# A change to a kernel

A Trainium2 kernel in raw Bass. Each change is traced through the code before it is run; then its result is given, and at the end why.

## The inputs

From the reference program:

~~~python
D_MODEL = 1024
BATCH = 1
SEQ = 512
DEPTH = 2
DEC_BATCH = 8
DEC_SEQ = 1
PAST_LEN = 1024
PAGE_SIZE = 128
N_MIXERS = 2
N_CONV_LAYERS = (DEPTH + 1) // 2
N_ATTN_LAYERS = DEPTH // 2
SC_WIDTH = 3
GROUPS = ((128, 1), (512, 4), (2048, 16))
N_GROUPS = len(GROUPS)
H_SLOT = 8
HEAD_DIM = 64
ATTN_WIDTH = H_SLOT * HEAD_DIM
QKV_WIDTH = N_GROUPS * 3 * ATTN_WIDTH
N_BUCKETS = 32
MAX_DISTANCE = 2048
QB = 128
D_FF = 2816
FFN_CONV_WIDTH = 3
EPS = 1e-6
SCALE = HEAD_DIM ** -0.5
NEG = -1e30
kernel_name = 'hybrid_shortconv_dilated_swa_convffn_step'
_drawn_inputs = setup_inputs
def setup_inputs(seed: int = 0) -> dict:
    key = jax.random.key(seed)
    ks = jax.random.split(key, 24)
    def nrm(k, shape, scale):
        return scale * jax.random.normal(k, shape, jnp.float32)
    buf = [min(win, PAST_LEN) for win, _ in GROUPS]
    return {
        'x_prompt': nrm(ks[0], (BATCH, SEQ, D_MODEL), 1.0),
        'x_sample': nrm(ks[1], (DEC_BATCH, DEC_SEQ, D_MODEL), 1.0),
        'state_sc_conv': nrm(ks[2], (N_CONV_LAYERS, DEC_BATCH, SC_WIDTH - 1, D_MODEL), 1.0),
        'cache_kv_d1': nrm(ks[3], (N_ATTN_LAYERS, DEC_BATCH, buf[0], 2, H_SLOT, HEAD_DIM), 1.0),
        'cache_kv_d4': nrm(ks[4], (N_ATTN_LAYERS, DEC_BATCH, buf[1], 2, H_SLOT, HEAD_DIM), 1.0),
        'cache_kv_d16': nrm(ks[5], (N_ATTN_LAYERS, DEC_BATCH, buf[2], 2, H_SLOT, HEAD_DIM), 1.0),
        'state_ffn_conv': nrm(ks[6], (DEPTH, DEC_BATCH, FFN_CONV_WIDTH - 1, D_FF), 1.0),
        'norm_mix': 1.0 + nrm(ks[7], (DEPTH, D_MODEL), 0.02),
        'norm_ffn': 1.0 + nrm(ks[8], (DEPTH, D_MODEL), 0.02),
        'sc_w_in': nrm(ks[9], (N_CONV_LAYERS, D_MODEL, 3 * D_MODEL), D_MODEL ** -0.5),
        'sc_conv_w': nrm(ks[10], (N_CONV_LAYERS, SC_WIDTH, D_MODEL), SC_WIDTH ** -0.5),
        'sc_w_out': nrm(ks[11], (N_CONV_LAYERS, D_MODEL, D_MODEL), D_MODEL ** -0.5),
        'attn_w_qkv': nrm(ks[12], (N_ATTN_LAYERS, D_MODEL, QKV_WIDTH), D_MODEL ** -0.5),
        'attn_q_norm': 1.0 + nrm(ks[13], (N_ATTN_LAYERS, HEAD_DIM), 0.02),
        'attn_k_norm': 1.0 + nrm(ks[14], (N_ATTN_LAYERS, HEAD_DIM), 0.02),
        'attn_w_out': nrm(ks[15], (N_ATTN_LAYERS, ATTN_WIDTH, D_MODEL), ATTN_WIDTH ** -0.5),
        'rel_bias': nrm(ks[16], (N_BUCKETS, N_GROUPS * H_SLOT), 0.5),
        'ffn_w_gate': nrm(ks[17], (DEPTH, D_MODEL, D_FF), D_MODEL ** -0.5),
        'ffn_w_up': nrm(ks[18], (DEPTH, D_MODEL, D_FF), D_MODEL ** -0.5),
        'ffn_conv_w': nrm(ks[19], (DEPTH, FFN_CONV_WIDTH, D_FF), FFN_CONV_WIDTH ** -0.5),
        'ffn_conv_b': nrm(ks[20], (DEPTH, D_FF), 0.02),
        'ffn_w_down': nrm(ks[21], (DEPTH, D_FF, D_MODEL), D_FF ** -0.5),
    }
def setup_inputs(seed=0):
    import zlib
    import numpy as np
    out = dict(_drawn_inputs(seed))
    spreads = {}
    factors = {'attn_q_norm': 8.0, 'attn_k_norm': 4.128, 'ffn_conv_b': 5.049}
    for name, (base, spread) in spreads.items():
        noise = np.random.default_rng([zlib.crc32(name.encode()), seed]).standard_normal(out[name].shape)
        drawn = base * np.exp(spread * noise) if base else spread * noise
        out[name] = __import__('jax').numpy.asarray(drawn.astype(out[name].dtype))
    for name, factor in factors.items():
        out[name] = (out[name] * factor).astype(out[name].dtype)
    return out
~~~

## The kernel

This version passes the check below. Parts that the changes do not touch are left out, as marked.

~~~python
import math
from contextlib import ExitStack
import numpy as np
import concourse.bass as bass
from concourse import mybir
F32 = mybir.dt.float32
F32R = mybir.dt.float32r
ALU = mybir.AluOpType
ACT = mybir.ActivationFunctionType
AX_X = mybir.AxisListType.X
P = 128
D = 1024
DK = D // P
SEQ = 512
NS = 8
HALF = 260
HP = SEQ // 2
# ... lines 18 to 35 left out
BIG = 3.0e38
EPS = 1e-6
SCALE = DH ** -0.5
NCLS = 4
CW = SEQ + 2 + 3 * NS
CO = CW - 2
# ... lines 42 to 45 left out
PC_MIX, PC_FFN, PC_SCW = 0, 2 * DK, 4 * DK
PC_L = (7 * DK, 7 * DK + 4 * FK)
NPC = 7 * DK + 8 * FK
# ... lines 49 to 54 left out
def bias_onehot():
    t = np.zeros((NB + 1, VW), np.float32)
    for g, off, n, top in ((0, 0, V0, SEQ - 1), (1, V0, 256, P - 1), (2, V0 + 256, 256, P - 1)):
        step = (1, 1, NCLS)[g]
# ... lines 59 to 91 left out
        self.eng, self.sem, self.base = eng, sem, 0
# ... lines 93 to 102 left out
def build(nc, x_prompt, x_sample, state_sc, cache1, cache4, cache16, state_ffn, norm_mix, norm_ffn, sc_w_in,
# ... lines 104 to 110 left out
    new_rows = nc.dram_tensor("new_rows", (NP_, 3, NG, NS, P), F32, kind="Internal").ap()
    bias_tab = nc.dram_tensor("bias_tab", (H, P, TBW), F32, kind="Internal").ap()
    with ExitStack() as ctx:
        def sb(name, shape, dt=F32):
            return ctx.enter_context(nc.sbuf_tensor(name, shape, dt))
        def sem(name):
            return ctx.enter_context(nc.semaphore(name))
        x = sb("x", [P, DK, 2, HALF])
        with ExitStack() as same:
            hh = same.enter_context(nc.sbuf_tensor("hh", [P, DK, 2, HALF], F32R))
            hl = same.enter_context(nc.sbuf_tensor("hl", [P, DK, 2, HALF], F32R))
        held = sb("held", [P, 2 * DK * 2 * HALF])
        r = sb("r", [P, 2, HALF])
        ssq = sb("ssq", [P, 2, HALF])
        wraw = sb("wraw", [P, 4, DK, P])
        wh = [sb(f"wh{s}", [P, DK, P], F32R) for s in range(2)]
        wl = [sb(f"wl{s}", [P, DK, P], F32R) for s in range(2)]
        u = sb("u", [P, CW])
        cv = sb("cv", [P, CO])
        sv = sb("sv", [P, CO])
        sq = sv[:, 0:2 * HALF].rearrange("p (h n) -> p h n", h=2)
        y32 = sb("y32", [P, 2, HALF])
        t1 = sb("t1", [P, 2, HALF])
        params = sb("params", [P, NPC])
# ... lines 135 to 138 left out
        ident = sb("ident", [P, P])
        rms_ones = sb("rms_ones", [P, P])
        head_ones = sb("head_ones", [P, P])
        gq = sb("gq", [P, 2])
        small = sb("small", [P, 16])
        ACTB = 2 * FK * 2 * HALF
        with ExitStack() as same:
            yh_r = same.enter_context(nc.sbuf_tensor("yh", [P, FK, 2, HALF], F32R))[:]
            yl_r = same.enter_context(nc.sbuf_tensor("yl", [P, FK, 2, HALF], F32R))[:]
# ... lines 148 to 150 left out
        pos = [NYT * 2 * HALF]
        def attn(cols):
            o = pos[0]
            if o < FK * 2 * HALF < o + cols:
                o = (FK + NYT) * 2 * HALF
# ... lines 156 to 158 left out
        TT = SEQ + NS
# ... lines 160 to 163 left out
        pt_g0 = [attn(SEQ) for _ in range(2)]
        pos[0] = (FK + NYT) * 2 * HALF
        kv_tok = attn(2 * NG * 4 * 2 * P).rearrange("p (u g t k d) -> p u g t k d", u=2, g=NG, t=4, k=2)
        tb = attn(2 * TBW).rearrange("p (j n) -> p j n", j=2)
        lg = [attn(6 * P) for _ in range(2)]
        pt_g12 = newh_tok[:]
        o32 = t1
        skv = sb("skv", [P, 3, NS, P])
        samp = sb("samp", [P, 3 * NG, NS])
        row_q = sb("row_q", [NG * NS, P])
        row_kv = sb("row_kv", [2 * NG * NS, P])
        rb = sb("rb", [NB + 1, NG * H])
        acc = ctx.enter_context(nc.psum_tensor("acc", [P, 2, 2, 512], F32))
        M = ctx.enter_context(nc.psum_tensor("M", [P, 2, 512], F32))
        N = ctx.enter_context(nc.psum_tensor("N", [P, 2, 512], F32))
        chunk_loaded = [sem(f"chunk_loaded{s}") for s in range(4)]
        hi_done = sem("hi_done")
        split_done = sem("split_done")
        chunk_used = sem("chunk_used")
        acc_free = sem("acc_free")
# ... lines 184 to 189 stand in the diff
        xs_arrived = sem("xs_arrived")
        gain_rows_in = sem("gain_rows_in")
        rows_in = sem("rows_in")
        gains_in = sem("gains_in")
        rb_in = sem("rb_in")
        pool_set = sem("pool_set")
        setup_t = sem("setup_t")
        params_ready = sem("params_ready")
        gain_ready = sem("gain_ready")
        xt_ready = sem("xt_ready")
        x_ready = sem("x_ready")
        h_ready = sem("h_ready")
        sq_ready = sem("sq_ready")
        hl_ready = sem("hl_ready")
        ssq_ready = sem("ssq_ready")
# ... lines 205 to 222 left out
        qsq_ready = sem("qsq_ready")
# ... lines 224 to 278 left out
        S_IN, S_OUT, S_GU0, S_DN0, S_QKV, S_WO, S_GU1, S_DN1 = stages
# ... lines 280 to 286 left out
        SLOT = NS * P
        def free_slot(i):
            o = 6 * P + i * SLOT
            return held[:, o:o + SLOT].rearrange("p (b d) -> p b d", b=NS)
# ... lines 291 to 296 left out
        W = 2 * NS
        sl, lt = u[0:W, 2:2 + NSC], u[:, 2 + NSC:2 + NSC + NG * W].rearrange("p (g m) -> p g m", g=NG)
        se, pts = cv[0:W, 0:NSC], cv[:, NSC:NSC + NG * W].rearrange("p (g m) -> p g m", g=NG)
        hots = y32[0:NB].rearrange("p h n -> p (h n)")[:, 0:NSC + 2]
        rbs = newh[0:NB, 0:NG * NP_ * W].rearrange("p (g q b h) -> p g q b h", g=NG, q=NP_, b=NS)
        B0, B1 = acc[:, 1, 0], acc[:, 1, 1]
        OUT = slice(2 * P, 3 * P)
        wo_h = yh_r[:, NYT:NYT + 2].rearrange("p f h n -> p (f h n)")[:, 0:DK * P].rearrange("p (m n) -> p m n", m=DK)
        wo_l = yl_r[:, NYT:NYT + 2].rearrange("p f h n -> p (f h n)")[:, 0:DK * P].rearrange("p (m n) -> p m n", m=DK)
        o = (NYT + 2) * 2 * HALF
        wo_raw = big[:, o:o + DK * P].rearrange("p (m n) -> p m n", m=DK)
        xin = big[:, 0:4 * D].rearrange("p (t n) -> p t n", t=4)
        xs_in = big[0:NS, 4 * D:5 * D]
        mix_rows = big[0:2 * DK, 10 * D:10 * D + P]
        rows = big[:, 5 * D:5 * D + 10 * P].rearrange("p (t n) -> p t n", t=10)
        hotb = big[0:NB + 1, 5 * D + 10 * P:5 * D + 10 * P + VW]
        vec_sb_t = big[0:H, 8 * D:8 * D + VW]
        ytok = big[:, 0:4 * D].rearrange("p (s n) -> p s n", s=4)
        xs_c = big[:, 4 * D:4 * D + DK * NS].rearrange("p (k n) -> p k n", k=DK)
# ... lines 316 to 321 stand in the diff
        @block.sync
        def _(sp):
            def load(st, it, c, w, k0, k1, col):
                g = st.chunk(it, c)
                sp.wait_ge(split_done, g + 1)
                sp.dma_start(wraw[:, c % 4, 0:k1 - k0, :], w[:, k0:k1, bass.ds(col, P)]) \
                    .then_inc(chunk_loaded[c % 4], 16)
            w = kmajor(sc_w_in[0])
            def load_in(it, c):
                load(S_IN, it, c, w, 0, DK, it * (4 * P) + (c % 3) * D + (c // 3) * P)
            x_tok = x_prompt[0].rearrange("(t p) n -> p t n", p=P)
            for i in range(4):
                s = slice(i * D // 4, (i + 1) * D // 4)
                sp.dma_start(xin[:, :, s], x_tok[:, :, s]).then_inc(x_in[i], 16)
                if i == 0:
# ... lines 337 to 460 left out
            for cc in range(9 * NP_):
# ... lines 462 to 471 left out
                if c == 8:
                    if p == 0:
                        sp.wait_ge(tab_out, 48)
                        sp.wait_ge(chunk_used, S_QKV.chunk0 + 1)
# ... lines 476 to 486 left out
            sp.wait_ge(chunk_used, S_QKV.chunk0 + 9 * NP_)
# ... lines 488 to 516 left out
        def _(pool):
            pool.memset(ident[:], 0.0).then_inc(pool_set, 1)
            pool.memset(rms_ones[:], 1.0 / D).then_inc(pool_set, 1)
            pool.memset(head_ones[:], 0.0).then_inc(pool_set, 1)
            pool.wait_ge(pool_set, 3)
            pool.affine_select(out=ident[:], in_=ident[:], compare_op=ALU.not_equal, fill=1.0, base=0,
                               pattern=[[-1, P]], channel_multiplier=1).then_inc(pool_set, 1)
            for i in range(2):
                pool.wait_ge(pool_set, 4 + i)
                s = slice(i * DH, i * DH + DH)
                pool.memset(head_ones[s, s], 1.0 / DH).then_inc(pool_set, 1)
# ... lines 528 to 531 left out
            with pool.Fori(0, NS) as b:
                n = 0
                for g, rows, pieces, desc in plan:
                    for i in range(pieces):
                        pool.wait_ge(chunk_used, b * 24 + (8 + 5 * n))
# ... lines 537 to 542 left out
            pool.wait_ge(copied, 16 * NS * 5)
# ... lines 544 to 552 left out
        def prompt(a):
            return a[:, :, 0:HP]
        def sample(a):
            return a[:, :, HP:HALF]
# ... lines 557 to 569 left out
        def _(act):
            ch = Chain(act, act_chain)
            act.dma_start(mix_rows, norm_mix.rearrange("l (k p) -> (l k) p", p=P)).then_inc(mix_rows_in, 16)
# ... lines 573 to 577 left out
            def split_hi(st, it, c):
                k = split_tiles(st, it, c)
                act.wait_ge(chunk_loaded[c % 4], st.loads(it, c))
                nc.scalar.activation(wh[c % 2][:, 0:k], wraw[:, c % 4, 0:k], ACT.Copy).then_inc(hi_done, 1)
            def step(st, it, c, last=False):
                g = st.chunk(it, c)
                act.wait_ge(chunk_used, g + 1)
                if last and c >= st.per_body - 2:
                    return
                for di, cc in ahead(st, c):
                    split_hi(st, it + di, cc)
            def gained(norm, m, n):
                act.wait_ge(x_ready, n + 1)
                c = GAIN[norm]
                if norm != 3:
                    act.wait_ge(ssq_ready, n + 1)
                nc.scalar.activation(hh[:, bass.ds(m, 1)], x[:, bass.ds(m, 1)], ACT.Copy,
                                     scale=params[:, bass.ds(m + c, 1)]).then_inc(h_ready, 1)
                if norm == 3:
                    act.wait_ge(ssq_ready, n + 1)
                nc.scalar.activation(sq, x[:, bass.ds(m, 1)].rearrange("p o h n -> p (o h) n"),
                                     ACT.Square).then_inc(sq_ready, 1)
            def rms(norm):
                act.wait_ge(ms_ready, 2 * norm + 2)
                ch.after(nc.scalar.activation(r[:], r[:], ACT.Ln))
                nc.scalar.activation(r[:], r[:], ACT.Exp, scale=-0.5).then_inc(r_ready, 1)
            def conv_act(v, f, hist, keep, nk, wcol, bcol):
                act.wait_ge(conv_done, v + 1)
                act.wait_ge(rows_kept, v + 1)
                ch.after(nc.scalar.activation(u_rows[:, :, 0:2],
                                              hist[:, :, bass.ds(f, 1)].rearrange("p (b w) o -> p b (w o)", w=2),
                                              ACT.Copy))
                act.wait_ge(u_ready, v + 1)
                if bcol is None:
                    nc.scalar.activation(cv[:], u[:, 0:CO], ACT.Copy,
                                         scale=params[:, bass.ds(f + wcol, 1)]).then_inc(c0_ready, 1)
                else:
                    nc.scalar.activation(cv[:], u[:, 0:CO], ACT.Identity, bias=params[:, bass.ds(f + bcol, 1)],
                                         scale=params[:, bass.ds(f + wcol, 1)]).then_inc(c0_ready, 1)
                k = newh[:, 0:18 * nk].rearrange("p (x f) -> p x f", f=nk)[:, :, bass.ds(f, 1)]
                nc.scalar.activation(k[:, 0:16].rearrange("p (b w) o -> p b (w o)", w=2), u_rows[:, :, 1:3], ACT.Copy)
                nc.scalar.activation(k[:, 16:18].rearrange("p w o -> p (w o)"), u[:, SEQ:SEQ + 2],
                                     ACT.Copy).then_inc(rows_kept, 1)
            def y_hi(n, slot):
                act.wait_ge(y_ready, n + 1)
                nc.scalar.activation(yh_r[:, bass.ds(slot, 1)].rearrange("p o h n -> p (o h) n"), y32[:],
# ... lines 624 to 644 stand in the diff
                for c in range(3):
                    if v or c:
                        step(S_IN, it, 3 * j + c)
                if v == 0:
                    act.wait_ge(params_ready, 2)
                conv_act(v, v, hist_sc, newh, DK, PC_SCW, None)
                y_hi(v, v)
            ch.end()
            def ffn(layer, gu, dn, norm, v0, y0, x0, next_norm):
                nc.scalar.preload_act_table(ACT.Silu)
                pc = PC_L[layer]
                def gates(it, opened):
                    ch.begin(it, 2)
                    for i in range(2):
                        f = it * 2 + i
                        if i or not opened:
                            step(gu, it, 2 * i)
                        conv_act(f + v0, f, hist_ffn[:, layer], newh, FK, pc, pc + 3 * FK)
                        act.wait_ge(conv_done, f + (v0 + 2))
                        nc.scalar.activation(sv[:], cv[:], ACT.Silu).then_inc(silu_ready, 1)
                        step(gu, it, 2 * i + 1)
# ... lines 666 to 672 left out
                def down(it, last):
                    for c in range(12):
                        step(dn, it, c, last)
# ... lines 676 to 702 left out
            for c in range(8):
                it = c // 4
                step(S_OUT, it, c % 4)
# ... lines 706 to 722 left out
            def scale_unit(n):
                act.wait_ge(inv_sum, n + 1)
                nc.scalar.activation(lg[1], lg[1], ACT.Copy, scale=small[:, 11:12]).then_inc(p_ready1, 1)
            def pt_copies(n, bank):
                act.wait_ge(pt_ready, 2 * n + 1)
                nc.scalar.activation(pt_g0[0], bank[:, 0, :], ACT.Copy).then_inc(pt_kept, 1)
                act.wait_ge(pt_ready, 2 * n + 2)
                nc.scalar.activation(pt_g12, B1, ACT.Copy).then_inc(pt_kept, 1)
                nc.scalar.activation(pt_g0[1], bank[:, 1, :], ACT.Copy).then_inc(pt_kept, 1)
            def head_rms(q):
# ... lines 733 to 736 left out
                nc.scalar.activation(inv, inv, ACT.Exp, scale=-0.5).then_inc(inv_ready, 1)
            def squares(q):
                act.wait_ge(qk_ready, q + 1)
                nc.scalar.activation(sq, qk_t[:, q % 2, :].rearrange("p (h n) -> p h n", h=2),
                                     ACT.Square).then_inc(qsq_ready, 1)
            def keep_kv(p, g):
# ... lines 743 to 745 left out
                nc.scalar.activation(kv_tok[:, p % 2, g].rearrange("p t k d -> p k t d"),
                                     N[:].rearrange("p k (t d) -> p k t d", t=4), ACT.Copy).then_inc(kv_kept, 1)
            def keep_queries(ps, bank):
# ... lines 749 to 751 left out
                nc.scalar.activation(row_q[:], bank[0:NG * NS, 0:P], ACT.Copy).then_inc(rowq_kept, 1)
            def pair_y(pair):
                act.wait_ge(o_kept, pair * NCLS + NCLS)
                dst = yh_r[:, pair, :, 0:HP]
                nc.scalar.activation(dst, o32[:].rearrange("p h n -> p (h n)")[:, 0:SEQ]
                                     .rearrange("p (h n) -> p h n", h=2), ACT.Copy).then_inc(yh_ready, 1)
# ... lines 758 to 802 left out
            for j in range(NCLS):
# ... lines 804 to 811 left out
                if j == 2:
                    act.wait_ge(wo3_in, 16)
                    nc.scalar.activation(wo_h, wo_raw, ACT.Copy).then_inc(wo3_hi, 1)
            pair_y(p)
            sample_y(p, M[:, 1])
# ... lines 817 to 819 left out
            step(S_GU1, 0, 0)
# ... lines 821 to 824 left out
            for i in (0, 1, 3, 5, None, 7):
                if i is None:
                    act.wait_ge(fin_ts, 1)
                    nc.scalar.activation(ys_tok[:, 0:D // 2], M[0:NS, 0, :], ACT.Copy).then_inc(fin_act, 1)
                else:
                    t, h2 = i % 4, i // 4
                    act.wait_ge(fin_t, i + 1)
                    nc.scalar.activation(ytok[:, t, h2 * D // 2:(h2 + 1) * D // 2], piece_bank(i),
                                         ACT.Copy).then_inc(fin_act, 1)
        @block.vector
        def _(dve):
            V = nc.vector
            ch = Chain(dve, dve_chain)
            def split_lo(st, it, c):
                dve.wait_ge(hi_done, st.chunk(it, c) + 1)
                k = split_tiles(st, it, c)
                V.tensor_tensor(wl[c % 2][:, 0:k], wraw[:, c % 4, 0:k], wh[c % 2][:, 0:k].bitcast(F32),
                                ALU.subtract).then_inc(split_done, 1)
            def splits(st, it, c, last=False):
                if last and c >= st.per_body - 2:
                    return
                for di, cc in ahead(st, c):
                    split_lo(st, it + di, cc)
            def gained(norm, m, n, last=False):
                hm = hh[:, bass.ds(m, 1)].rearrange("p o h n -> p (o h) n").bitcast(F32)
                xm = x[:, bass.ds(m, 1)].rearrange("p o h n -> p (o h) n")
                dve.wait_ge(h_ready, n + 1)
                V.scalar_tensor_tensor(out=hl[:, bass.ds(m, 1)].rearrange("p o h n -> p (o h) n"), in0=xm,
                                       scalar=params[:, bass.ds(m + GAIN[norm], 1)], in1=hm,
                                       op0=ALU.mult, op1=ALU.subtract).then_inc(hl_ready, 1)
                dve.wait_ge(sq_ready, n + 1)
                dve.wait_ge(ssq_ready, n + 1)
                V.tensor_tensor(ssq[:], ssq[:], sq, ALU.add).then_inc(ssq_ready, 1)
            def rms(norm):
                dve.wait_ge(ms_ready, 2 * norm + 1)
                V.tensor_scalar(r[:], N[:, :, 0:HALF], EPS, None, ALU.add).then_inc(ms_ready, 1)
                if norm == 3:
                    splits(S_GU1, 0, 0)
                ch.after(V.memset(ssq[:], 0.0))
                dve.wait_ge(r_ready, norm + 1)
            def residual(st, it, c, par, m, n):
                xm = x[:, bass.ds(m, 1)].rearrange("p o h n -> p (o h) n")
                dve.wait_ge(chunk_used, st.chunk(it, c) + 1)
                V.tensor_tensor(xm, acc[:, par, :, 0:HALF], xm, ALU.add).then_inc(x_ready, 1)
                dve.wait_ge(x_ready, n + 1)
                dve.sem_inc(acc_free, 1)
            def taps(v, f, w1, w2):
                dve.wait_ge(c0_ready, v + 1)
                ch.after(V.scalar_tensor_tensor(out=cv[:], in0=u[:, 1:1 + CO], scalar=params[:, bass.ds(f + w1, 1)],
                                                in1=cv[:], op0=ALU.mult, op1=ALU.add))
                V.scalar_tensor_tensor(out=cv[:], in0=u[:, 2:2 + CO], scalar=params[:, bass.ds(f + w2, 1)],
                                       in1=cv[:], op0=ALU.mult, op1=ALU.add).then_inc(conv_done, 1)
            def y_lo(n, slot):
                dve.wait_ge(yh_ready, n + 1)
                V.tensor_tensor(yl_r[:, bass.ds(slot, 1)].rearrange("p o h n -> p (o h) n"), y32[:],
                                yh[:, bass.ds(slot, 1)].rearrange("p o h n -> p (o h) n"),
                                ALU.subtract).then_inc(yl_ready, 1)
                dve.wait_ge(yl_ready, n + 1)
            V.memset(small[:, 0:1], 0.0).then_inc(split_done, 4)
            V.memset(small[:, 7:8], EPS).then_inc(conv_done, 1)
            V.memset(u[:, 0:2], 0.0).then_inc(rows_kept, 1)
            V.memset(rb[NB:NB + 1, :], 1.0).then_inc(gain_ready, 1)
# ... lines 887 to 919 stand in the diff
                it, j = v // 4, v % 4
                for c, dst in enumerate((bb[:], cc_[:], xx)):
                    k = 3 * j + c
                    dve.wait_ge(chunk_used, S_IN.chunk(it, k) + 1)
                    src = M if v == 0 and c == 2 else acc[:, k % 2]
                    V.tensor_tensor(dst, src[:, :, 0:HALF], r[:], ALU.mult).then_inc(acc_free, 1)
# ... lines 926 to 932 stand in the diff
                        V.tensor_copy(hist_ffn[:, 0].rearrange("p x f -> p (x f)"), N[:, 1, 0:16 * FK]) \
                            .then_inc(params_ready, 1)
                dve.wait_ge(acc_free, S_IN.tile(it, 3 * j + 2) + 3)
                dve.wait_ge(rows_kept, v + 1)
                V.tensor_tensor(u_prompt, prompt(cc_), prompt(xx), ALU.mult)
                V.tensor_tensor(u_new, sample(cc_), sample(xx), ALU.mult).then_inc(u_ready, 1)
                dve.wait_ge(u_ready, v + 1)
                taps(v, v, PC_SCW + DK, PC_SCW + 2 * DK)
                dve.wait_ge(conv_done, v + 2)
                ch.after(V.tensor_tensor(prompt(y32), prompt(bb), conv_prompt(cv), ALU.mult))
                ch.after(V.tensor_tensor(sample(y32), sample(bb), conv_rows(cv), ALU.mult))
# ... lines 944 to 950 stand in the diff
            dve.wait_ge(gains_in, 64)
            V.tensor_scalar(gq[:, 0:1], gq[:, 0:1], SCALE, None, ALU.mult).then_inc(gain_ready, 1)
            def rows_flush(n):
                dve.wait_ge(rows_t, n + 1)
                if n == 0:
                    V.tensor_copy(newh_tok[:, 0:P], N[:, 1, 0:P])
                    V.tensor_copy(newh_tok[0:16, P:2 * P], N[0:16, 1, P:2 * P]).then_inc(rows_tok, 1)
                else:
                    dve.wait_ge(out_done, 16 * (2 if n == 1 else 7 + 2 * NG))
                    nt = 18 * FK // 4
                    V.tensor_copy(newh_tok[0:nt, :], N[0:nt, 1, :]).then_inc(rows_tok, 1)
            for m in range(DK):
                it, c = m // 4, m % 4
                residual(S_OUT, it, c, c % 2, m, m + DK)
                splits(S_OUT, it, c)
                gained(1, m, m + DK)
                if m == 1:
                    rows_flush(0)
                    dve.wait_ge(vec_mm, 1)
                    V.tensor_copy(vec_sb_t[:, 0:1024], M[0:H].rearrange("p h n -> p (h n)"))
                    V.tensor_copy(vec_sb_t[:, 1024:1536], N[0:H, 0, :]).then_inc(vec_sb, 1)
# ... lines 972 to 974 left out
            def ffn(layer, gu, dn, v0, x0, next_norm, rows_n):
                pc = PC_L[layer]
                def gates(it, opened):
                    ch.begin(it, 6)
                    for i in range(2):
                        f = it * 2 + i
                        dve.wait_ge(chunk_used, gu.chunk(it, 2 * i) + 1)
                        dve.wait_ge(rows_kept, f + (v0 + 1))
                        V.tensor_tensor(u_prompt, acc[:, 0, :, 0:HP], prompt(r), ALU.mult)
                        V.tensor_tensor(u_new, acc[:, 0, :, HP:HALF], sample(r), ALU.mult).then_inc(u_ready, 1)
                        dve.wait_ge(u_ready, f + (v0 + 1))
                        dve.sem_inc(acc_free, 1)
                        if i or not opened:
                            splits(gu, it, 2 * i)
                        taps(f + v0, f, pc + FK, pc + 2 * FK)
                        dve.wait_ge(silu_ready, f + (layer * FK + 1))
                        V.tensor_tensor(prompt(t1), conv_prompt(sv), prompt(r), ALU.mult)
                        ch.after(V.tensor_tensor(sample(t1), conv_rows(sv), sample(r), ALU.mult))
                        dve.wait_ge(chunk_used, gu.chunk(it, 2 * i + 1) + 1)
                        ch.after(V.tensor_tensor(y32[:], acc[:, 1, :, 0:HALF], t1[:], ALU.mult))
                        dve.sem_inc(acc_free, 1)
                        dve.sem_inc(y_ready, 1)
                        splits(gu, it, 2 * i + 1)
# ... lines 998 to 1004 left out
                def down(it, last):
                    for c in range(12):
                        if c % 3 < 2:
                            dve.wait_ge(chunk_used, dn.chunk(it, c) + 1)
                            splits(dn, it, c, last)
                        else:
                            m = it * 4 + c // 3
                            residual(dn, it, c, (c // 3) % 2, m, m + x0)
                            splits(dn, it, c, last)
# ... lines 1014 to 1029 left out
            def unit_max(n, h2):
# ... lines 1031 to 1033 left out
                ch.after(V.tensor_tensor_reduce(out=lg[h2][:, 0:SEQ], in0=M[:, h2, :], in1=tb[:, h2, b0:b0 + SEQ],
                                                scale=-1.0, scalar=BIG, op0=ALU.add, op1=ALU.min,
# ... lines 1036 to 1040 left out
            def unit_scale(n):
                dve.wait_ge(e_ready, 2 * n + 1)
                ch.after(V.reciprocal(small[:, 3:4], small[:, 2:3]))
                V.tensor_scalar(lg[0], lg[0], small[:, 3:4], None, ALU.mult).then_inc(p_ready0, 1)
# ... lines 1045 to 1049 left out
            def tile_out(cc):
                p, c = divmod(cc, 9)
                g = c // 3
                dve.wait_ge(chunk_used, S_QKV.chunk(0, cc) + 1)
# ... lines 1054 to 1079 left out
            def normalise(p, i):
# ... lines 1081 to 1093 left out
                V.scalar_tensor_tensor(out=new_row(p, isk, g), in0=qk_t[:, q % 2, SEQ:TT], scalar=gq[:, isk:isk + 1],
                                       in1=iv[:, SEQ:TT], op0=ALU.mult, op1=ALU.mult).then_inc(norm_ready, 1)
            def keep_rows(ps):
# ... lines 1097 to 1099 left out
                V.tensor_copy(row_kv[:], B0[0:2 * NG * NS, OUT]).then_inc(row_kept, 1)
            def pair_y(pair):
                dve.wait_ge(yh_ready, pair + (DK + FK + 1))
                V.tensor_tensor(yl_r[:, pair, :, 0:HP], o32[:].rearrange("p h n -> p (h n)")[:, 0:SEQ]
                                .rearrange("p (h n) -> p h n", h=2), yh[:, pair, :, 0:HP],
                                ALU.subtract).then_inc(yl_ready, 1)
            def key_products(ps, g):
# ... lines 1107 to 1115 left out
                V.tensor_tensor(k, k, squery(ps, g)[0:SK[g]], ALU.mult).then_inc(samp_prod, 1)
            def key_sums(ps, g):
                dve.wait_ge(samp_prod, 3 * ps + g + 1)
                k = skey(ps, g)[0:SK[g]].rearrange("p b (h d) -> p (b h) d", h=2)
                V.tensor_reduce(out=lt[0:SK[g], g, :], in_=k, axis=AX_X, op=ALU.add).then_inc(samp_lt, 1)
# ... lines 1121 to 1124 left out
            def sample_norm(ps):
                dve.wait_ge(samp_e, ps + 1)
                ch.after(V.reciprocal(small[0:W, 5:6], small[0:W, 5:6]))
                V.tensor_scalar(se, se, small[0:W, 5:6], None, ALU.mult).then_inc(samp_p, 1)
# ... lines 1129 to 1133 left out
            def sample_y(ps, bank):
                dve.wait_ge(ys_hi, ps + 1)
                for h2 in range(2):
                    s = slice(h2 * DH, h2 * DH + DH)
                    last = V.tensor_tensor(yl_r[s, ps, :, HP:HALF],
# ... lines 1139 to 1187 left out
            def part_residual(m):
                xm = x[:, m]
                dve.wait_ge(chunk_used, S_WO.chunk(0, m) + 1)
                V.tensor_tensor(xm, acc[:, 0, :, 0:HALF], xm, ALU.add).then_inc(acc_free, 1)
# ... lines 1192 to 1198 left out
            for j in range(NCLS):
# ... lines 1200 to 1207 left out
                if j == 3:
# ... lines 1209 to 1211 left out
                    V.tensor_tensor(wo_l, wo_raw, wo_h.bitcast(F32), ALU.subtract).then_inc(wo3_lo, 1)
                if j:
                    unit_o(n - 1, N[:, 1])
                splits(S_WO, 0, 2 * j)
# ... lines 1216 to 1218 left out
                if j == 3:
                    sample_pts(p, M[:, 0])
                splits(S_WO, 0, 2 * j + 1)
# ... lines 1222 to 1224 left out
            unit_o(n0 + 3, N[:, 1])
            pair_y(p)
            sample_y(p, M[:, 1])
            def last_residual(m):
# ... lines 1229 to 1231 left out
                V.tensor_tensor(x[:, m], (M, N)[m % 2][:, :, 0:HALF], x[:, m], ALU.add).then_inc(x_ready, 1)
# ... lines 1233 to 1241 left out
            for j in range(2):
                last = V.tensor_copy(xs_c[:, :, j * HS:(j + 1) * HS], x[:, :, j, HP:HALF])
            last.then_inc(fin_xs, 1)
            for i in (2, 4, None, 6):
                if i is None:
                    dve.wait_ge(fin_ts, 1)
                    V.tensor_copy(ys_tok[:, D // 2:D], M[0:NS, 1, :]).then_inc(fin_dve, 1)
# ... lines 1249 to 1253 left out
        def _(pe):
            T = nc.tensor
            def transpose(out, in_):
                k = in_.shape[0]
                return T.transpose(out, in_, ident[0:k, 0:k])
            def products(st, it, c, par, nk, xh, xl, k0, first, last, inserts=None, free_d=2):
                g = st.chunk(it, c)
                pe.wait_ge(split_done, g + 5)
                for k in range(nk):
                    if inserts and k in inserts:
                        inserts[k]()
                    for n, (w, a) in enumerate(((wh, xh), (wh, xl), (wl, xh))):
                        for h2 in range(2):
                            ins = T.matmul(acc[:, par, h2, 0:HALF], w[c % 2][:, k, :], a[:, k0 + k, h2, :],
                                           start=(first and k == 0 and n == 0),
                                           stop=(last and k == nk - 1 and n == 2))
                ins.then_inc(chunk_used, 1)
            def free_acc(st, it, t, d=2):
                pe.wait_ge(acc_free, st.tile(it, t) + (3 - d))
            def mean_square(norm):
                pe.wait_ge(ssq_ready, (norm + 1) * DK + 1)
                for h2 in range(2):
                    ins = T.matmul(N[:, h2, 0:HALF], rms_ones[:], ssq[:, h2, :], start=True, stop=True)
                ins.then_inc(ms_ready, 1)
            def first_chunk(norm):
                def at(k):
                    pe.wait_ge(hl_ready, norm * DK + k + 1)
                    if k == DK - 1:
                        mean_square(norm)
                return {k: (lambda k=k: at(k)) for k in range(DK)}
            def k_step(dst, c, k, xh, xl, first, last):
                for n, (w, a) in enumerate(((wh, xh), (wh, xl), (wl, xh))):
                    for h2 in range(2):
# ... lines 1287 to 1332 stand in the diff
                    transpose(N[:, 0, 8 * FK + P:8 * FK + P + 5 * DK], rows[0:5 * DK, 0, :])
                    for i in range(2):
                        transpose(N[:, 0, i * 4 * FK:(i + 1) * 4 * FK], rows[0:4 * FK, 1 + i, :])
                    transpose(N[:, 0, 8 * FK:8 * FK + P], rows[:, 3, :])
                    for j in range(3):
                        n = min(P, 16 * FK - j * P)
                        ins = transpose(N[:, 1, j * P:j * P + n], rows[0:n, 4 + j, :])
                    ins.then_inc(setup_t, 1)
                ins = k_step(M, 0, k, hh, hl, k == 0, k == DK - 1)
            ins.then_inc(chunk_used, 1)
            def state_rows():
                pe.wait_ge(params_ready, 2)
                for j in range(3):
                    n = min(P, 16 * FK - j * P)
                    ins = transpose(N[:, 1, j * P:j * P + n], rows[0:n, 7 + j, :])
                ins.then_inc(setup_t, 1)
            for c in range(3, 12):
                free_acc(S_IN, 0, c)
                products(S_IN, 0, c, c % 2, DK, hh, hl, 0, True, True, {4: state_rows} if c == 3 else None)
            for c in range(12):
                free_acc(S_IN, 1, c)
                products(S_IN, 1, c, c % 2, DK, hh, hl, 0, True, True)
            pe.wait_ge(yl_ready, DK - 1)
            for c in range(2):
                free_acc(S_OUT, 0, c)
                pe.wait_ge(split_done, S_OUT.chunk(0, c) + 5)
                for k in range(DK - 1):
                    k_step(acc[:, c], c, k, yh_r, yl_r, k == 0, False)
            pe.wait_ge(yl_ready, DK)
            for c in range(2):
                k_step(acc[:, c], c, DK - 1, yh_r, yl_r, False, True).then_inc(chunk_used, 1)
            pe.wait_ge(rows_kept, DK + 1)
            pe.wait_ge(params_ready, 3)
            transpose(N[:, 1, 0:P], newh[:, 0:P])
            transpose(N[0:16, 1, P:2 * P], newh[:, P:P + 16]).then_inc(rows_t, 1)
            pe.wait_ge(rb_in, 32)
            pe.wait_ge(gain_ready, 1)
            for g, lo, out in ((0, 0, M[0:H, 0, :]), (0, 512, M[0:H, 1, :]),
                               (1, V0, N[0:H, 0, 0:256]), (2, V0 + 256, N[0:H, 0, 256:512])):
                w = out.shape[-1]
                ins = T.matmul(out, rb[:, g * H:(g + 1) * H], hotb[:, lo:lo + w], start=True, stop=True)
# ... lines 1374 to 1382 left out
            def ffn(layer, gu, dn, y0, norm):
                for c in range(4) if norm is not None else (2, 3):
                    free_acc(gu, 0, c)
                    products(gu, 0, c, c % 2, DK, hh, hl, 0, True, True, first_chunk(norm) if c == 0 else None)
                with pe.Fori(1, FK // 2) as it:
                    for c in range(4):
                        free_acc(gu, it, c)
                        products(gu, it, c, c % 2, DK, hh, hl, 0, True, True)
                pe.wait_ge(rows_kept, DK + (layer + 1) * FK + 1)
                nt = 18 * FK // 4
                for j in range(4):
                    ins = transpose(N[0:nt, 1, j * P:(j + 1) * P], newh[:, j * nt:(j + 1) * nt])
# ... lines 1395 to 1475 left out
            def query_row_transpose(ps):
                pe.wait_ge(norm_ready, 6 * ps + 5)
                transpose(M[0:NG * NS, 0, 0:P], samp[:, 0:NG].rearrange("p t b -> p (t b)")).then_inc(rowq_t, 1)
            def row_transpose(ps):
                transpose(B0[0:2 * NG * NS, OUT], samp[:, NG:3 * NG].rearrange("p t b -> p (t b)")).then_inc(row_t, 1)
# ... lines 1481 to 1595 left out
            pe.wait_ge(split_done, S_GU1.chunk(0, 0) + 5)
            for m in range(DK):
# ... lines 1598 to 1604 left out
                if m >= 2:
                    pe.wait_ge(hl_ready, m + (3 * DK - 1))
                    k_step(acc[:, 0], 0, m - 2, hh, hl, m == 2, False)
                if m == 5:
                    free_acc(S_GU1, 0, 1)
                    pe.wait_ge(split_done, S_GU1.chunk(0, 1) + 5)
                if m >= 5:
                    k_step(acc[:, 1], 1, m - 5, hh, hl, m == 5, False)
            pe.wait_ge(hl_ready, 4 * DK - 1)
            k_step(acc[:, 0], 0, DK - 2, hh, hl, False, False)
            pe.wait_ge(hl_ready, 4 * DK)
            k_step(acc[:, 0], 0, DK - 1, hh, hl, False, True).then_inc(chunk_used, 1)
# ... lines 1617 to 1619 left out
            ins.then_inc(chunk_used, 1)
# ... lines 1621 to 1659 left out
~~~

## The check

Each version is built for the chip and then run in the instruction-level simulator with its race detector on. The run must end, and the outputs must be finite and agree with the reference within bounds. A version can fail by a data race, a semaphore race, a deadlock, NaN or inf, wrong values, a read of memory that it has not written, or a refusal by the build. The simulator fills memory that was never written with NaN and refuses most reads of bytes that still belong to an earlier tile. The race detector takes semaphore waits and drains, with what follows from them, as order. Queue order serves between TensorE's matmuls and transposes, except in the row-tile case below; on another engine it does not order a compute instruction's write after an earlier compute instruction's read, whatever the distance. It also counts as data races, when nothing orders them, two engines on one PSUM bank and 32-partition quadrant, reads included; two matmuls from different row tiles of one tiling mode into one bank and quadrant; and two Pool instructions in which different Q7 cores both read or both write the same 16 partitions, the cores being counted from each operand's start partition. A wait on an engine's compute instruction covers its earlier compute instructions. Most reads of SBUF or PSUM bytes last written under another tensor's name are refused, padding included.

## Change 1, to the kernel above

~~~diff
--- before.py
+++ after.py
@@ -184,6 +184,9 @@
         dve_chain = sem("dve_chain")
         act_chain = sem("act_chain")
         x_in = [sem(f"x_in{i}") for i in range(4)]
+        hi_first = sem("hi_first")
+        lo_first = sem("lo_first")
+        rows_split = sem("rows_split")
         x_even = sem("x_even")
         x_odd = sem("x_odd")
         mix_rows_in = sem("mix_rows_in")
@@ -316,6 +319,10 @@
         ys_tok = big[0:NS, 5 * D:6 * D]
         OUT_ALL = 16 * (2 + 2 * 5 + 2 * NG + 9)
         PIECE = ((0, 1), (0, 2), (1, 1), (0, 3), (1, 2), (0, 4), (1, 4), (0, 6))
+        def x_bank(m):
+            return (M[:, 0], M[:, 1], N[:, 0], N[:, 1])[m % 4].rearrange("p (h n) -> p h n", h=2)
+        def x_square(m):
+            return (t1[:], sq)[m % 2] if m else ssq[:]
         def piece_bank(i):
             return (M[:, 0], M[:, 1], N[:, 0], N[:, 1], acc[:, 0, 0], acc[:, 0, 1], acc[:, 1, 0], acc[:, 1, 1])[i]
         block = ctx.enter_context(nc.Block())
@@ -624,21 +631,39 @@
                                      ACT.Copy).then_inc(yh_ready, 1)
             nc.scalar.preload_act_table_set("natural_log_exp_and_others")
             act.wait_ge(params_ready, 1)
+            def x_high(m):
+                act.wait_ge(xt_ready, m + 1)
+                nc.scalar.activation(hh[:, m, :, 0:HP], x_bank(m), ACT.Copy,
+                                     scale=params[:, PC_MIX + m:PC_MIX + m + 1]).then_inc(h_ready, 1)
+            def x_copy(m):
+                act.wait_ge(hl_ready, m + 1)
+                nc.scalar.activation(x[:, m, :, 0:HP], x_bank(m), ACT.Copy).then_inc(x_odd, 1)
+            x_high(0)
+            act.wait_ge(chunk_loaded[0], 16)
+            nc.scalar.activation(wh[0][:, 0:DK // 2], wraw[:, 0, 0:DK // 2], ACT.Copy).then_inc(hi_first, 1)
+            x_high(1)
+            nc.scalar.activation(wh[0][:, DK // 2:DK], wraw[:, 0, DK // 2:DK], ACT.Copy).then_inc(hi_done, 1)
+            x_high(2)
+            x_copy(1)
+            x_high(3)
+            x_copy(3)
+            split_hi(S_IN, 0, 1)
+            x_high(4)
+            x_high(5)
+            x_copy(5)
+            x_high(6)
+            x_high(7)
+            x_copy(7)
             for m in range(DK):
+                if m >= 2:
+                    act.wait_ge(ssq_ready, m)
                 if m % 2:
-                    act.wait_ge(xt_ready, m + 1)
-                    nc.scalar.activation(x[:, m, :, 0:HP], M[:, 1, :].rearrange("p (h n) -> p h n", h=2),
-                                         ACT.Copy).then_inc(x_odd, 1)
                     act.wait_ge(x_odd, (m + 1) // 2)
                 else:
                     act.wait_ge(x_even, m // 2 + 1)
-                nc.scalar.activation(hh[:, m], x[:, m], ACT.Copy,
-                                     scale=params[:, PC_MIX + m:PC_MIX + m + 1]).then_inc(h_ready, 1)
-                if m < 2:
-                    split_hi(S_IN, 0, m)
-                act.wait_ge(ssq_ready, m + 1)
-                nc.scalar.activation(sq if m else ssq[:], x[:, m], ACT.Square).then_inc(sq_ready, 1)
-            step(S_IN, 0, 0)
+                nc.scalar.activation(x_square(m), x[:, m], ACT.Square).then_inc(sq_ready, 1)
+                if m == 4:
+                    step(S_IN, 0, 0)
             rms(0)
             for v in range(DK):
                 it, j = v // 4, v % 4
@@ -887,33 +912,60 @@
             V.memset(ssq[:], 0.0).then_inc(ssq_ready, 1)
             V.memset(small[:, 6:7], 0.0).then_inc(acc_free, 2)
             dve.wait_ge(setup_t, 1)
-            V.tensor_copy(params[:, 0:2 * DK], N[:, 1, 0:2 * DK]).then_inc(params_ready, 1)
+            V.tensor_copy(params[:, 0:2 * DK], acc[:, 1, 0, 0:2 * DK]).then_inc(params_ready, 1)
+            dve.wait_ge(setup_t, 2)
             V.tensor_copy(x[:, :, :, HP:HALF],
-                          N[:, 1, 64:64 + DK * NS].rearrange("p (m h n) -> p m h n", m=DK, h=2))
+                          N[:, 1, 64:64 + DK * NS].rearrange("p (m h n) -> p m h n", m=DK, h=2)).then_inc(rows_split, 1)
+            dve.wait_ge(rows_split, 1)
+            dve.wait_ge(params_ready, 1)
+            gained_rows = cv[:, 0:DK * NS].rearrange("p (m h n) -> p m h n", m=DK, h=2)
+            V.tensor_tensor(gained_rows.rearrange("p m h n -> p m (h n)"),
+                            N[:, 1, 64:64 + DK * NS].rearrange("p (m n) -> p m n", m=DK),
+                            params[:, PC_MIX:PC_MIX + DK].rearrange("p (m o) -> p m o", o=1).to_broadcast([P, DK, NS]),
+                            ALU.mult).then_inc(rows_split, 1)
+            dve.wait_ge(rows_split, 2)
+            V.tensor_copy(hh[:, :, :, HP:HALF], gained_rows).then_inc(rows_split, 1)
+            dve.wait_ge(rows_split, 3)
+            V.tensor_tensor(hl[:, :, :, HP:HALF], gained_rows, hh[:, :, :, HP:HALF].bitcast(F32),
+                            ALU.subtract).then_inc(rows_split, 1)
+            def x_low(m):
+                dve.wait_ge(h_ready, m + 1)
+                V.scalar_tensor_tensor(out=hl[:, m, :, 0:HP], in0=x_bank(m),
+                                       scalar=params[:, PC_MIX + m:PC_MIX + m + 1],
+                                       in1=hh[:, m, :, 0:HP].bitcast(F32), op0=ALU.mult,
+                                       op1=ALU.subtract).then_inc(hl_ready, 1)
             def x_copy(m):
-                dve.wait_ge(xt_ready, m + 1)
-                V.tensor_copy(x[:, m, :, 0:HP], M[:, 0, :].rearrange("p (h n) -> p h n", h=2)).then_inc(x_even, 1)
+                V.tensor_copy(x[:, m, :, 0:HP], x_bank(m)).then_inc(x_even, 1)
+            x_low(0)
+            dve.wait_ge(hi_first, 1)
+            V.tensor_tensor(wl[0][:, 0:DK // 2], wraw[:, 0, 0:DK // 2], wh[0][:, 0:DK // 2].bitcast(F32),
+                            ALU.subtract).then_inc(lo_first, 1)
+            x_low(1)
             x_copy(0)
+            dve.wait_ge(hi_done, 1)
+            V.tensor_tensor(wl[0][:, DK // 2:DK], wraw[:, 0, DK // 2:DK], wh[0][:, DK // 2:DK].bitcast(F32),
+                            ALU.subtract).then_inc(split_done, 1)
+            x_low(2)
+            x_copy(2)
+            x_low(3)
+            split_lo(S_IN, 0, 1)
+            x_low(4)
+            x_low(5)
+            x_copy(4)
+            x_low(6)
+            x_low(7)
+            x_copy(6)
             for m in range(DK):
-                if m < 2:
-                    split_lo(S_IN, 0, m)
-                if m % 2 == 0 and m + 2 < DK:
-                    if m:
-                        x_copy(m + 2)
-                dve.wait_ge(h_ready, m + 1)
-                V.scalar_tensor_tensor(out=hl[:, m], in0=x[:, m], scalar=params[:, PC_MIX + m:PC_MIX + m + 1],
-                                       in1=hh[:, m].bitcast(F32), op0=ALU.mult, op1=ALU.subtract).then_inc(hl_ready, 1)
-                if m == 0:
-                    x_copy(2)
                 dve.wait_ge(sq_ready, m + 1)
                 dve.wait_ge(ssq_ready, m + 1)
                 if m:
-                    V.tensor_tensor(ssq[:], ssq[:], sq, ALU.add).then_inc(ssq_ready, 1)
+                    V.tensor_tensor(ssq[:], ssq[:], x_square(m), ALU.add).then_inc(ssq_ready, 1)
                 else:
                     dve.sem_inc(ssq_ready, 1)
+                if m == 4:
+                    splits(S_IN, 0, 0)
             dve.wait_ge(x_odd, DK // 2)
             dve.sem_inc(x_ready, DK)
-            splits(S_IN, 0, 0)
             rms(0)
             bb, cc_, xx = t1, y32, sv[:, 0:2 * HALF].rearrange("p (h n) -> p h n", h=2)
             for v in range(DK):
@@ -926,7 +978,7 @@
                     if v or c:
                         splits(S_IN, it, k)
                     if v == 0 and c == 1:
-                        dve.wait_ge(setup_t, 2)
+                        dve.wait_ge(setup_t, 3)
                         V.tensor_copy(params[:, 7 * DK:NPC], N[:, 0, 0:8 * FK])
                         V.tensor_copy(params[:, 2 * DK:7 * DK], N[:, 0, 8 * FK + P:8 * FK + P + 5 * DK])
                         V.tensor_copy(hist_sc[:].rearrange("p x f -> p (x f)"), N[:, 0, 8 * FK:8 * FK + P])
@@ -944,7 +996,7 @@
                 dve.sem_inc(y_ready, 1)
                 y_lo(v, v)
                 if v == 0:
-                    dve.wait_ge(setup_t, 3)
+                    dve.wait_ge(setup_t, 4)
                     V.tensor_copy(hist_ffn[:, 1].rearrange("p x f -> p (x f)"), N[:, 1, 0:16 * FK]) \
                         .then_inc(params_ready, 1)
             ch.end()
@@ -1287,46 +1339,69 @@
                         ins = T.matmul(dst[:, h2, 0:HALF], w[c % 2][:, k, :], a[:, k, h2, :],
                                        start=(first and n == 0), stop=(last and n == 2))
                 return ins
-            pe.wait_ge(pool_set, 6)
+            def warm(n):
+                for _ in range(n):
+                    T.matmul(acc[:, 1, 1, 0:P], ident[:], ident[:], start=True, stop=True)
+            def x_transpose(m):
+                if m % 2 == 0:
+                    pe.wait_ge(x_in[m // 2], 16)
+                if m == 3:
+                    pe.wait_ge(rows_split, 4)
+                if m >= 4:
+                    pe.wait_ge((x_even, x_odd)[m % 2], (m - 4) // 2 + 1)
+                for t in range(4):
+                    ins = transpose(x_bank(m).rearrange("p h n -> p (h n)")[:, t * P:(t + 1) * P],
+                                    xin[:, t, m * P:(m + 1) * P])
+                ins.then_inc(xt_ready, 1)
+            pe.wait_ge(pool_set, 4)
+            warm(4)
             pe.wait_ge(mix_rows_in, 16)
-            transpose(N[:, 1, 0:2 * DK], mix_rows)
+            transpose(acc[:, 1, 0, 0:2 * DK], mix_rows).then_inc(setup_t, 1)
+            warm(2)
             pe.wait_ge(xs_arrived, 16)
             for m in range(DK):
                 ins = transpose(N[:, 1, 64 + m * NS:64 + (m + 1) * NS], xs_in[:, m * P:(m + 1) * P])
             ins.then_inc(setup_t, 1)
-            def x_transpose(m):
-                if m % 2 == 0:
-                    pe.wait_ge(x_in[m // 2], 16)
-                if m >= 2:
-                    pe.wait_ge((x_even, x_odd)[m % 2], m // 2)
-                for t in range(4):
-                    ins = transpose(M[:, m % 2, t * P:(t + 1) * P], xin[:, t, m * P:(m + 1) * P])
-                ins.then_inc(xt_ready, 1)
-            for m in range(2):
-                x_transpose(m)
+            pe.wait_ge(pool_set, 6)
+            x_transpose(0)
+            x_transpose(1)
+            warm(4)
             free_acc(S_IN, 0, 0)
             free_acc(S_IN, 0, 1)
+            pe.wait_ge(rows_split, 4)
             for m in range(DK):
-                if m + 2 < DK:
-                    x_transpose(m + 2)
-                pe.wait_ge(hl_ready, m + 1)
-                if m == 0:
-                    pe.wait_ge(split_done, 5)
-                ins = k_step(acc[:, 0], 0, m, hh, hl, m == 0, m == DK - 1)
+                if m:
+                    if m + 2 < DK:
+                        x_transpose(m + 2)
+                    pe.wait_ge(hl_ready, m + 1)
+                    if m == DK // 2:
+                        pe.wait_ge(split_done, 5)
+                    ins = k_step(acc[:, 0], 0, m, hh, hl, False, m == DK - 1)
+                else:
+                    for n, (w, a) in enumerate(((wh, hh), (wh, hl), (wl, hh))):
+                        pe.wait_ge(*((hi_first, 1), (hl_ready, 1), (lo_first, 1))[n])
+                        if n == 0:
+                            pe.wait_ge(h_ready, 1)
+                        if n == 2:
+                            x_transpose(2)
+                        for h2 in range(2):
+                            T.matmul(acc[:, 0, h2, 0:HALF], w[0][:, 0, :], a[:, 0, h2, :], start=(n == 0), stop=False)
                 if m == DK - 1:
                     ins.then_inc(chunk_used, 1)
-                if m == 2:
+                if m == 4:
                     pe.wait_ge(split_done, 6)
-                if m >= 2:
-                    k_step(acc[:, 1], 1, m - 2, hh, hl, m == 2, False)
-            k_step(acc[:, 1], 1, DK - 2, hh, hl, False, False)
-            k_step(acc[:, 1], 1, DK - 1, hh, hl, False, True).then_inc(chunk_used, 1)
-            mean_square(0)
+                if m >= 4:
+                    k_step(acc[:, 1], 1, m - 4, hh, hl, m == 4, False)
+            for m in range(4, DK):
+                ins = k_step(acc[:, 1], 1, m, hh, hl, False, m == DK - 1)
+            ins.then_inc(chunk_used, 1)
             pe.wait_ge(split_done, 7)
             pe.wait_ge(x_even, DK // 2)
             pe.wait_ge(x_odd, DK // 2)
             for k in range(DK):
-                if k == 4:
+                if k == 2:
+                    mean_square(0)
+                if k == 6:
                     pe.wait_ge(ms_ready, 2)
                     pe.wait_ge(rows_in, 16 * 11)
                     pe.wait_ge(gain_rows_in, 16 * 2)
~~~

### Trace

1. Inventory, in diff order.
 - Three semaphores are added: hi_first, lo_first, rows_split.
 - x_bank(m) maps m%4 to M0, M1, N0, N1. x_square(m) maps to ssq (m=0), sq (odd) or t1 (even).
 - ACT: x_high writes hh from PSUM; odd x_copy; chunk 0 is split in halves; the squares become a later loop with step(S_IN,0,0) at m==4.
 - DVE: params are read from acc[:,1,0]; the sample columns of hh, hl are built through cv; x_low, even x_copy, the half splits, a late ssq loop.
 - setup_t thresholds become 3 and 4.
 - PE: warm into acc[:,1,1], four-bank transposes, chunk 0 tile 0 in three waits, chunk 1 delayed by 4, mean_square at k==2, row transposes at k==6.

2. setup_t. The mix transpose raises it to 1, the xs transposes to 2, the k==6 rows to 3, state_rows to 4, all on PE in order. DVE waits 1, 2, 3, 4 at matching reads. pool_set: three memsets, then affine_select after `pool_set, 3`, so 4 means ident is finished, which is enough for warm and transposes. rms_ones and head_ones are first needed after `pe.wait_ge(pool_set, 6)`.

3. Bank acc[:,1]. Does warm or a later product collide with the DVE read of params? The mix transpose and that read use acc[:,1,0]; warm uses acc[:,1,1], another bank. Products enter acc[:,1] at m==4, after PE has waited rows_split 4, and DVE reaches that only past `dve.wait_ge(params_ready, 1)`. Their start=True at k 0 replaces the warm data. Ordered.

4. Sample columns. xs lands in N1, columns 64 to 127. DVE copies it to x (rows_split 1), multiplies into cv (2), copies to hh (3), subtracts into hl (4); each step waits for the previous. Shapes: cv's 64 columns become [P,8,2,4], HALF-HP = 4, and the gain is [P,8,1] broadcast to [P,8,8]. Only one input is PSUM. cv is first written here under its own name, before read. The next writer of N1 is x_transpose(3), behind rows_split 4. hh goes to F32R by a DVE copy as hl does by a DVE op, and hl subtracts the stored bits. The outputs merge to 16 runs of 4, so the dimension count is no obstacle.

5. Bank rotation. For bank m the accesses are PE write (xt_ready m+1), ACT x_high, DVE x_low on h_ready m+1, then DVE x_copy for even m, or ACT x_copy on hl_ready m+1 for odd m. So ACT and DVE never read one bank at once.
 - m=4 onto M0 waits x_even 1: x_copy(0), which follows x_low(0) on DVE, which followed x_high(0).
 - m=5 waits x_odd 1: x_copy(1), after x_low(1).
 - m=6 waits x_even 2, m=7 waits x_odd 2: x_copy(2), x_copy(3).
 - After the loop PE waits both at 4 before M and, later, N are reused.
 x_in[m//2] covers columns 256i to 256i+255, that is tiles 2i and 2i+1; odd m follows even m on PE. Closed.

6. Chunk 0 halves. ACT writes wh[0] tiles 0-3 (hi_first), then 4-7 (hi_done 1). DVE writes wl tiles 0-3 (lo_first), then 4-7 (split_done 4+1=5). PE tile 0 waits hi_first and h_ready 1, then hl_ready 1, then lo_first; tiles 1-3 use the first half; m==4 waits split_done 5. split_lo of chunk 1 gives 6, waited before acc[:,1]. Chunk 2 gives 7. SP's loads wait split_done g+1, so chunk 4 replaces wraw slot 0 only at 5, after both halves were read. start is set on n==0 of tile 0 for both h2 banks and False afterwards. The x_transpose(2) inside the open group writes N0, a different bank from acc[:,0].

7. Does the new interleave cycle? PE m=0 needs ACT's x_high(0), hi_first and DVE's lo_first, none behind PE beyond transposes 0 and 1. m=1 runs x_transpose(3) before waiting. DVE x_low(2) needs x_high(2), fed by transpose 2 inside m=0; x_low(3) needs transpose 3 in m=1. ACT x_copy(3) waits hl_ready 4, DVE's own sequence needing no later ACT item. PE m=2 issues transpose 4 after x_even 1, m=3 transpose 5, m=4 transpose 6, m=5 transpose 7, each ahead of the hl_ready wait of that trip. split_done 6 at m=4 needs split_hi(1), placed before x_high(4). No cycle appears.

8. Squares. The old `ssq_ready, m + 1` wait is gone for m=0 and 1. Can ACT's square into ssq beat the DVE memset? ACT waits x_even 1 first; that is on x_copy(0), later than the memset on DVE, and a wait on an engine's compute instruction covers its earlier compute instructions. ACT m=3 rewrites sq after ssq_ready 3, the add of m=1; m=4 rewrites t1 after 4, the add of m=2; m=7 after 7, the add of m=5. Reads of x: the even copy, the odd copy and the sample columns (written before x_even 1) are all waited for.

9. step at m==4 waits chunk_used 1, emitted by PE's acc0 product at m=7, which needs hl_ready 8, issued before the square loop. It then writes wh[0] for chunk 2 after PE finished and after split_done 5. DVE's splits at m==4 waits hi_done 3. What `ahead` returns is in left-out lines, but its call is unchanged, and v==0, c==0 still skips the second call. PE then gets split_done 7.

10. mean_square at k==2 waits ssq_ready 9; DVE needs no PE progress past chunk_used 1 for it. It writes N0 and N1 while the open group sits in M. N's readers ended at x_even 4 and x_odd 4. DVE then reads N and raises ms_ready to 2, waited at k==6 before rows overwrite N. chunk_used stays in order 1, 2, 3.

11. Later reuse of t1 as bb and sv as xx by DVE: t1's last read is the add of m=6, waited as ssq_ready 8 in trip 7; sq's last read is covered by ms_ready 1, which followed ssq_ready 9. cv is next written by ACT after u_ready, far past rows_split 4. Totals of h_ready, hl_ready and sq_ready stay 8, so later thresholds hold.

12. The riskiest new access is the reuse of a transpose bank four tiles later, closed by `pe.wait_ge((x_even, x_odd)[m % 2], (m - 4) // 2 + 1)` with the h_ready/hl_ready alternation; second is the dropped ssq wait, closed through x_even. No fault was found; a pass is expected.

Verdict before the run: it passes the check (chance of passing: 88 in 100).

### Result

The version passed the check. It also gave the right result on a Trainium2 chip.

## Why change 1 passed

A near version failed with a data race:

~~~text
RaceCondition: Single-core race (core 0)
READ(head_ones) without proper synchronization with prior op WRITE(head_ones) which is Pool instruction #10, but this READ is only synchronized with Pool instructions through #9.
Prior Instruction I-755 :  PL Memset wait:S[pool_set]>=4 out=[dt.float32@head_ones_set:[[128, 64], [1, 64]]] mode=Const constant=1015021568  update:S[pool_set]++1
Current Instruction I-7096 :  PE Matmult wait:S[qsq_ready]>=1 out=[dt.float32@N_set:[[1024, 128], [1, 260]]] in=[dt.float32@sv_set:[[536, 128], [1, 260]], dt.float32@head_ones_set:[[128, 128], [1, 128]]] start_tensor_calc=True stop_tensor_calc=True tile_size=(128, 128) tile_position=(0, 0) 
~~~

From that version to this one:

~~~diff
--- before.py
+++ after.py
@@ -1363,4 +1363,5 @@
                 ins = transpose(N[:, 1, 64 + m * NS:64 + (m + 1) * NS], xs_in[:, m * P:(m + 1) * P])
             ins.then_inc(setup_t, 1)
+            pe.wait_ge(pool_set, 6)
             x_transpose(0)
             x_transpose(1)
~~~

The change lets the tensor queue start earlier: the old opening `pe.wait_ge(pool_set, 6)` becomes `pe.wait_ge(pool_set, 4)`. By the printed Pool code, 4 covers the memsets of `ident`, `rms_ones` and `head_ones` and the `affine_select`, which is enough for `warm` and the transposes. Counts 5 and 6 belong to the two `pool.memset(head_ones[s, s], 1.0 / DH)` writes. The added `pe.wait_ge(pool_set, 6)` before `x_transpose(0)` still covers them.

The near version differs only by lacking that line. Its message names Pool instruction #10, Memset I-755, waiting `pool_set]>=4`, which fits the first half-write of `head_ones`. The matmul I-7096 reads `head_ones` and is ordered only through #9, likely the `affine_select`. A read so much later in the program is still a race, because no wait orders it after the write; the message decides this. The second half-write, count 6, was equally uncovered, though the message does not name it.

The other new risk, reuse of four PSUM banks, holds by `pe.wait_ge((x_even, x_odd)[m % 2], (m - 4) // 2 + 1)`: each awaited copy follows that bank's `x_high` and `x_low`. The run on the chip also gave the right result.

The trace in hindsight. The forecast was right. Step 2 decided it: it separated count 4, enough for `ident`, from the wait on 6 that precedes the `head_ones` reads, which is the line the near version lacks. Step 5 closed the bank rotation, with x_even 1 and 2 and x_odd 1 and 2 for tiles 4 to 7. Recounts agree: ssq_ready ends at 9, setup_t at 4, split_done reaches 7. Step 9 relied on `ahead`, whose body is left out; the pass settles that doubt for the simulator.

To carry over. When a wait at the head of a queue is lowered to start work sooner, list every write that the dropped counts covered and find the later wait that still orders each one before its first reader, however distant that reader is.
